# A change to a kernel

A Trainium2 kernel in Tile. Each change is traced through the code before it is run; then its result is given, and at the end why.

## The inputs

From the reference program:

~~~python
D_MODEL = 1024
BATCH = 1
SEQ = 512
DEPTH = 1
DEC_BATCH = 1
DEC_SEQ = 1024
PAST_LEN = 128
HEAD_DIM = 64
MIX_WIDTH = D_MODEL
ATTN_HEADS = (MIX_WIDTH // 2) // HEAD_DIM
ATTN_WIDTH = ATTN_HEADS * HEAD_DIM
GLA_HEADS = (MIX_WIDTH - ATTN_WIDTH) // HEAD_DIM
GLA_DV = HEAD_DIM
GLA_DK = HEAD_DIM // 2
GLA_KW = GLA_HEADS * GLA_DK
GLA_VW = GLA_HEADS * GLA_DV
GATE_RANK = 16
GATE_TAU = 16.0
GLA_CHUNK = 32
DIL_PAIRS = ((128, 1), (512, 4), (2048, 16))
D_FF = ((8 * D_MODEL // 3 + 127) // 128) * 128
CONV_WIDTH = 3
EPS = 1e-6
NEG = -1e30
IN_SIZES = (ATTN_WIDTH, ATTN_WIDTH, ATTN_WIDTH, GLA_KW, GLA_KW, GLA_VW, GLA_VW, GATE_RANK)
IN_WIDTH = sum(IN_SIZES)
IN_OFFSETS = [int(v) for v in np.cumsum(IN_SIZES)[:-1]]
kernel_name = "hybrid_dilated_gla_encoder"
_drawn_inputs = setup_inputs
def setup_inputs(seed: int = 0) -> dict:
    key = jax.random.key(seed)
    ks = jax.random.split(key, 20)
    nrm = lambda k, shape, s: jax.random.normal(k, shape, jnp.float32) * s
    gain = lambda k, shape: 1.0 + 0.05 * jax.random.normal(k, shape, jnp.float32)
    return {
        "x_prompt": nrm(ks[0], (BATCH, SEQ, D_MODEL), 1.0),
        "x_sample": nrm(ks[1], (DEC_BATCH, DEC_SEQ, D_MODEL), 1.0),
        "norm_mix_pre": gain(ks[2], (DEPTH, D_MODEL)),
        "w_in": nrm(ks[3], (DEPTH, D_MODEL, IN_WIDTH), D_MODEL ** -0.5),
        "w_gate_fwd": nrm(ks[4], (DEPTH, GATE_RANK, GLA_KW), GATE_RANK ** -0.5),
        "b_gate_fwd": nrm(ks[5], (DEPTH, GLA_KW), 0.1),
        "w_gate_bwd": nrm(ks[6], (DEPTH, GATE_RANK, GLA_KW), GATE_RANK ** -0.5),
        "b_gate_bwd": nrm(ks[7], (DEPTH, GLA_KW), 0.1),
        "gla_norm": gain(ks[8], (DEPTH, GLA_DV)),
        "w_out": nrm(ks[9], (DEPTH, MIX_WIDTH, D_MODEL), MIX_WIDTH ** -0.5),
        "norm_mix_post": gain(ks[10], (DEPTH, D_MODEL)),
        "norm_ffn_pre": gain(ks[11], (DEPTH, D_MODEL)),
        "w_up": nrm(ks[12], (DEPTH, D_MODEL, 2 * D_FF), D_MODEL ** -0.5),
        "conv_w": nrm(ks[13], (DEPTH, CONV_WIDTH, D_FF), CONV_WIDTH ** -0.5),
        "conv_b": nrm(ks[14], (DEPTH, D_FF), 0.02),
        "w_down": nrm(ks[15], (DEPTH, D_FF, D_MODEL), D_FF ** -0.5),
        "norm_ffn_post": gain(ks[16], (DEPTH, D_MODEL)),
    }
def setup_inputs(seed=0):
    import zlib
    import numpy as np
    out = dict(_drawn_inputs(seed))
    spreads = {}
    factors = {'conv_b': 4.963}
    for name, (base, spread) in spreads.items():
        noise = np.random.default_rng([zlib.crc32(name.encode()), seed]).standard_normal(out[name].shape)
        drawn = base * np.exp(spread * noise) if base else spread * noise
        out[name] = __import__('jax').numpy.asarray(drawn.astype(out[name].dtype))
    for name, factor in factors.items():
        out[name] = (out[name] * factor).astype(out[name].dtype)
    return out
~~~

## The kernel

This version passes the check below. Parts that the changes do not touch are left out, as marked.

~~~python
from contextlib import ExitStack
import concourse.bass as bass
import concourse.tile as tile
from concourse import mybir
from concourse._compat import with_exitstack
F32 = mybir.dt.float32
F32R = mybir.dt.float32r
BF16 = mybir.dt.bfloat16
FP16 = mybir.dt.float16
U8 = mybir.dt.uint8
ACTF = mybir.ActivationFunctionType
ALU = mybir.AluOpType
PSUM = bass.MemoryType.PSUM
D = 1024
NK = D // 128
CH = 512
HEADS = 8
# ... lines 18 to 24 left out
PART = 2.0 ** -15
SEQS = ((0,), (1, 2))
O_Q, O_K, O_V, O_GQ, O_GK, O_GV, O_GR = 0, 512, 1024, 1536, 1792, 2048, 2560
def _run(gen):
    for _ in gen:
        pass
def _weave(main, side, n_main, n_side):
    at = done = 0
    for cost in main:
        at += cost
        while done < min(n_side, at * n_side / n_main):
            step = next(side, n_side)
            if step is None:
                break
            done += step
    _run(side)
def _pipeline(n, stages):
    for step in range(n + len(stages) - 1):
        for s in range(len(stages) - 1, -1, -1):
# ... lines 44 to 49 stand in the diff
        yield cost
    _run(side)
class _Weights:
    LOAD, SCALE, HI, LO = 1, 2, 3, 2
    def __init__(self, nc, pool, units, width):
        self.nc, self.pool, self.units, self.width = nc, pool, units, width
        self.raw, self.hi, self.parts = {}, {}, {}
        self.at = {"load": 0, "measure": 0, "hi": 0, "lo": 0}
        self.i = 0
        self.queue, self.full = [], []
    def _load(self, i):
        if i in self.raw:
            return
        w, k0, nk, c0, n, *kind = self.units[i]
        m = 2 if self.units[i + 1:i + 2] == [(w, k0 + nk, nk, c0, n, *kind)] else 1
        t = self.pool.tile([128, 2 * self.width], F32, name="w_raw", tag="w_raw", bufs=6)
        self.nc.sync.dma_start(out=t[:, :m * nk * n].rearrange("p (k n) -> p k n", n=n),
                               in_=w[k0 * 128:(k0 + m * nk) * 128, c0:c0 + n].rearrange("(k p) c -> p k c", p=128))
        for j in range(m):
            self.raw[i + j] = t[:, j * nk * n:(j + 1) * nk * n]
    def _measure(self, i):
        group, first = self.units[i][5:]
        if first and group.measure(self.raw[i]):
            self.full.append(group)
    def _finish(self):
        for group in self.full:
            group.finish()
        self.full.clear()
    def _hi(self, i):
        raw, group = self.raw[i], self.units[i][5]
        hi = self.pool.tile([128, self.width], F32R if group is None else FP16, name="w_hi", tag="w_hi", bufs=4)
        self.hi[i] = hi[:, :raw.shape[1]]
        self.nc.scalar.activation(out=self.hi[i], in_=raw, func=ACTF.Copy, scale=1.0 if group is None else group.scale)
    def _lo(self, i):
        raw, hi, group = self.raw[i], self.hi.pop(i), self.units[i][5]
        lo = self.pool.tile([128, self.width], F32R if group is None else FP16, name="w_lo", tag="w_lo", bufs=3)
        lo = lo[:, :raw.shape[1]]
        if group is None:
            self.nc.vector.tensor_tensor(out=lo, in0=raw, in1=hi.bitcast(F32), op=ALU.subtract)
        else:
            self.nc.vector.scalar_tensor_tensor(out=lo, in0=raw, scalar=group.scale, in1=hi,
                                                op0=ALU.mult, op1=ALU.subtract)
        self.parts[i] = tuple(t.rearrange("p (a n) -> p a n", a=self.units[i][2]) for t in (hi, lo))
    def later(self, steps, fn):
        self.queue.append((self.i + steps - 1, fn))
    def flush(self, upto=None):
        while True:
            due = [x for x in self.queue if upto is None or x[0] <= upto]
# ... lines 98 to 100 left out
            self.queue.remove(x)
            x[1]()
    def _upto(self, nm, fn, i):
        while self.at[nm] <= min(i, len(self.units) - 1):
            fn(self.at[nm])
            self.at[nm] += 1
    def ahead(self, i):
        end = min(i + self.HI + self.SCALE, len(self.units) - 1)
        if self.units[end][6]:
            while self.units[end + 1:end + 2] and self.units[end + 1][5] is self.units[end][5]:
# ... lines 111 to 120 stand in the diff
        self.i += 1
        return self.parts.pop(i)
@with_exitstack
def encoder(ctx, tc, xp, xs, n_pre, w_in, wg, g_gla, w_out, n_post, n_ffn_pre, w_up, conv, w_down,
            n_ffn_post, ident, cums, masks, nbias, miss_keys, yp, ys):
    nc = tc.nc
    X = [xp, xs[0:CH], xs[CH:2 * CH]]
    Y = [yp, ys[0:CH], ys[CH:2 * CH]]
    const = ctx.enter_context(tc.tile_pool(name="const", bufs=1))
    wpool = ctx.enter_context(tc.tile_pool(name="w", bufs=1))
    act0 = ctx.enter_context(tc.tile_pool(name="act0", bufs=1))
    act1 = ctx.enter_context(tc.tile_pool(name="act1", bufs=1))
    tmp = ctx.enter_context(tc.tile_pool(name="tmp", bufs=2))
    dense = [ctx.enter_context(tc.tile_pool(name="dense", bufs=4, space=PSUM))]
    spare = [ctx.enter_context(tc.tile_pool(name="spare", bufs=4, space=PSUM))]
    def bank(pool=spare):
        return pool[-1].tile([128, 512], F32, name="bank", tag="bank")
    LEN = [CH * len(cs) for cs in SEQS]
    QK = [[tc.dram_tile([2, 128, n], FP16, name=f"qk{i}_{m}") for m in range(8)] for i, n in enumerate(LEN)]
    GQK = [[tc.dram_tile([128, n], F32, name=f"gqk{i}_{m}") for m in range(4)] for i, n in enumerate(LEN)]
    V2 = [tc.dram_tile([HEADS, n, 2 * DH], FP16, name=f"v2{i}") for i, n in enumerate(LEN)]
    GV = [tc.dram_tile([n, 512], F32, name=f"gv{i}") for i, n in enumerate(LEN)]
    SG = [tc.dram_tile([n, 512], F32, name=f"sg{i}") for i, n in enumerate(LEN)]
# ... lines 144 to 147 left out
    idt = const.tile([128, 128], F32, name="idt")
    nc.sync.dma_start(out=idt, in_=ident)
    neg_half = const.tile([128, 8], F32, name="neg_half")
    nc.vector.memset(neg_half, -0.5)
    ones = const.tile([128, 128], F32, name="ones")
    nc.vector.memset(ones, 1.0)
    def power_of_two(t, src, scale):
        inv_sqrt(t, src, scale * 2.0 ** -30, 1e-36)
        bits = t.bitcast(mybir.dt.uint32)
        nc.vector.tensor_scalar(out=bits, in0=bits, scalar1=0x7F800000, scalar2=None, op0=ALU.bitwise_and)
    def times(out, a, b):
        nc.gpsimd.tensor_scalar(out=out, in0=a, scalar1=b, scalar2=None, op0=ALU.mult)
        return out
    class Rows:
        def __init__(self, nm):
            self.scale = const.tile([128, 1], F32, name=f"rows_{nm}")
        def set(self, gain):
            top = small()
            nc.vector.tensor_reduce(out=top, in_=gain, axis=mybir.AxisListType.X, op=ALU.max,
                                    apply_absolute_value=True)
            nc.vector.tensor_tensor(out=top, in0=top, in1=top, op=ALU.mult)
            power_of_two(self.scale, top, float(D))
# ... lines 170 to 176 stand in the diff
            if self.at == 0:
                self.sums = tmp.tile([128, 8], F32, name="sums", tag="sums", bufs=4)
            junk = wpool.tile([128, 2 * 272], BF16, name="w_junk", tag="w_junk", bufs=1)
            nc.scalar.activation(out=junk[:, :raw.shape[1]], in_=raw, func=ACTF.Square,
                                 accum_out=self.sums[:, self.at:self.at + 1])
            self.at += 1
            return self.at == self.n
        def finish(self):
            ps, total = bank(), small()
            nc.tensor.matmul(ps[:, 0:self.n], ones, self.sums[:, 0:self.n], start=True, stop=True)
            nc.vector.tensor_reduce(out=total, in_=ps[:, 0:self.n], axis=mybir.AxisListType.X, op=ALU.add)
            power_of_two(self.scale, total, 1.0)
            u = self.undo[:, 0:1]
            times(u, self.scale, self.rows.scale)
            nc.vector.reciprocal(out=u, in_=u)
            for i, x in enumerate(self.more):
# ... lines 193 to 203 stand in the diff
        nc.sync.dma_start(out=t, in_=src.unsqueeze(0).to_broadcast([128, D]))
        return t
    units = []
    def fm_units(w, c0, *kind):
        for k0 in range(0, NK, 4):
            units.append((w, k0, 4, c0, 128, *kind))
    FM = [O_Q + 128 * m for m in range(4)] + [O_K + 128 * m for m in range(4)] \
        + [O_GQ, O_GQ + 128, O_GK, O_GK + 128]
    FM_ORDER = [0, 4, 1, 5, 2, 6, 3, 7, 8, 9, 10, 11]
    TM = [(O_V, 256), (O_V + 256, 256), (O_GV, 256), (O_GV + 256, 256), (O_GR, 256), (O_GR + 256, 272)]
    G_FM = [Group(f"fm{i}", 4, r_pre, scores=i < 4) for i in range(6)]
    G_TM = [Group(f"tm{i}", 4, r_pre, (1.0 / PART / P_SCALE, None, 0.5)[i // 2]) for i in range(6)]
    G_UP = [Group(f"up{b}", 4, r_fpre, 0.5) for b in range(NFB)]
    GROUPS = [range(i, i + 3) for i in range(0, 18, 3)] + [range(18, 22)]
    ORDER = []
    for gi, g in enumerate(GROUPS):
        for j, b in enumerate(g):
            ORDER.append(("up", b))
            if j == 0 and gi:
                ORDER.append(("down", gi - 1))
    ORDER.append(("down", len(GROUPS) - 1))
    def units_fm(i0, i1, first):
        for i in range(i0, i1):
            fm_units(w_in, FM[FM_ORDER[i]], G_FM[i // 2], first)
    def units_tm(blocks, chunks, first):
        for j in blocks:
            c0, n = TM[j]
            for again in range(1 if n == 256 else chunks):
                for k0 in range(0, NK, 2):
                    units.append((w_in, k0, 2, c0, n, G_TM[j], first and not again))
    def units_outproj():
        for k0 in range(NK):
            for half in range(2):
                units.append((w_out, k0, 1, half * 512, 512, None, False))
    def units_ffn(order, n, first):
        for kind, i in order:
            if kind == "up":
                fm_units(w_up, i * 128, G_UP[i], first)
                fm_units(w_up, FF + i * 128, G_UP[i], first)
            else:
                for half in list(range(2)) * (n if i == len(GROUPS) - 1 else 1):
                    for k0 in GROUPS[i]:
                        units.append((w_down, k0, 1, half * 512, 512, None, False))
# ... lines 247 to 260 left out
    W = _Weights(nc, wpool, units, 2 * 272)
# ... lines 262 to 267 left out
    def split_psum(ps, hi, lo, scale=None):
        nc.scalar.activation(out=hi, in_=ps, func=ACTF.Copy, scale=1.0 if scale is None else scale)
        top = hi.bitcast(F32) if hi.dtype == F32R else hi
# ... lines 271 to 279 left out
        pool, bufs = xpool[-1]
# ... lines 281 to 286 left out
    def inv_rms(src):
        ss, r = small(), small()
# ... lines 289 to 294 left out
    def norm_T(tiles, gain, rows, dst, first=None):
        st = {}
        def load(i):
# ... lines 298 to 322 left out
    def store_fm(c, i, ps):
        seq, o0 = where(c)
# ... lines 325 to 335 left out
    def store_tm(c, j, t, ps):
        seq, o0 = where(c)
# ... lines 338 to 340 left out
        one = undo[:, 0:1]
# ... lines 342 to 352 left out
        else:
            c0 = (j - 4) * 256
# ... lines 355 to 369 left out
        for k0 in range(0, NK, 4):
# ... lines 371 to 384 left out
    def inproj_lead(chunks, n):
        ps = [[bank(dense) for _ in range(n)] for _ in chunks]
        ws = []
        for (c, hT), banks in zip(chunks, ps):
            for half in range(2):
                cols = slice(half * 256, (half + 1) * 256)
                for m in range(n):
                    for k0 in range(0, NK, 4):
                        if len(ws) < n * 2:
                            ws.append(W.next())
# ... lines 395 to 401 left out
    def inproj_tm(chunks, blocks):
        for j in blocks:
            n = TM[j][1]
            share = 2 if n == 256 else 1
            for todo in [chunks] if share == 2 else [[x] for x in chunks]:
                ps = []
                for k0 in range(0, NK, 2):
                    wh, wl = W.next()
                    ps = ps or [[bank(dense) for _ in range(4 // share)] for _ in todo]
# ... lines 411 to 420 left out
    def attention(seq):
        cs = SEQS[seq]
        T = CH * len(cs)
        nkt, nh = T // 128, len(cs)
        bw = 384 + T + 256
        first = [max(0, qt - 2) * 128 for qt in range(nkt)]
        nbuf = 2
# ... lines 428 to 451 stand in the diff
            def bias_ranges(qt, k0, k1):
                own = (qt + 1) * 128 if qt < 2 else 0
                if k0 < own:
                    e = min(k1, own)
                    yield k0, e, (0, 128)[qt] + k0
                    k0 = e
# ... lines 458 to 471 stand in the diff
                    st["m"] = miss
                t = st[h, qt]
                ps = st.pop((h, qt, k0))
# ... lines 475 to 481 stand in the diff
                    st[h, qt] = (t, m)
            def expo(h, qt):
# ... lines 484 to 493 stand in the diff
                kf = first[qt]
                rs = up.tile([128, 1], F32, name="rs", tag="rs", bufs=4)
                nc.vector.reciprocal(out=rs, in_=den)
                nc.gpsimd.tensor_scalar(out=rs, in0=rs, scalar1=P_SCALE, scalar2=None, op0=ALU.mult)
                n = T - kf
                p = up.tile([128, 2 * T], FP16, name="p", tag="p", bufs=3)
                nc.scalar.activation(out=p[:, 0:n], in_=t[:, kf:T], func=ACTF.Copy, scale=rs)
                st[h, qt] = (t, rs, p)
            def part_lo(h, qt):
                t, rs, p = st[h, qt]
                kf = first[qt]
                n = T - kf
                nc.vector.scalar_tensor_tensor(out=p[:, n:2 * n], in0=t[:, kf:T], scalar=rs, in1=p[:, 0:n],
                                               op0=ALU.mult, op1=ALU.subtract)
                st[h, qt] = p
            def turn(h, qt):
                if qt % 2 == 0:
                    pts[h, qt // 2] = up.tile([128, 2 * nkt, 256], FP16, name="pt", tag="pt", bufs=3)
                o = (qt % 2) * 128
                nb = nkt - first[qt] // 128
                nc.sync.dma_start_transpose(out=pts[h, qt // 2][:, 0:2 * nb, o:o + 128],
                                            in_=st.pop((h, qt))[:, 0:2 * nb * 128])
            def turned(pt, qp, s, kt, n):
                k0, k1 = (first[2 * qp + i] // 128 for i in range(2))
                a = s * (nkt - k0) + kt - k0
                if n == 128:
                    return pt[:, a, 0:128]
                b = s * (nkt - k1) + kt - k1
# ... lines 522 to 526 left out
            def pv(h, qp):
                v = vs[h]
                pt = pts.pop((h, qp))
                ps = bank()
                k0 = first[2 * qp + 1] // 128
                todo = [(kt, 256) for kt in range(k0, nkt)]
# ... lines 533 to 538 left out
                pvs[h, qp] = ps
            def out(h, qp):
                ps = pvs.pop((h, qp))
                a = up.tile([DH, 256], F32, name="oa", tag="oa")
                o2 = up.tile([DH, 2, 256], F32R, name="o2", tag="o2")
                undo = G_TM[h // 4].undo
                nc.scalar.activation(out=a, in_=ps[DH:128, :256], func=ACTF.Copy, scale=undo[DH:128, 1:2])
                nc.vector.scalar_tensor_tensor(out=a, in0=ps[0:DH, :256], scalar=undo[0:DH, 1:2], in1=a,
                                               op0=ALU.mult, op1=ALU.add)
                nc.scalar.activation(out=o2[:, 0], in_=a, func=ACTF.Copy)
# ... lines 549 to 551 left out
                                  in_=o2.bitcast(F32))
            steps = []
            for h in range(HEADS):
                for qt in range(nkt):
                    n = T - first[qt]
                    w = n if n <= CH else n // 2
                    for k0 in range(first[qt], T, w):
                        steps.append((h, qt, k0, k0 + w, k0 + w == T))
# ... lines 560 to 565 stand in the diff
            ends = {max(i for i, x in enumerate(steps) if x[0] == h): h + nbuf for h in range(HEADS - nbuf)}
            for i in range(len(steps) + 12):
                for lag, fn, kind in reversed(stages):
                    if not 0 <= i - lag < len(steps):
                        continue
                    x = steps[i - lag]
                    if kind == "piece":
                        fn(*x)
                    elif x[4] and kind == "tile":
                        fn(x[0], x[1])
                    elif x[4] and x[1] % 2:
# ... lines 577 to 582 stand in the diff
                        yield None
                    load(h)
                if i - 9 in ends:
                    load_v(ends[i - 9])
                yield True
    def gates(seq):
        with tc.tile_pool(name=f"gg{seq}", bufs=1, side="right", reuse_waits="tile") as sm:
            wgt = sm.tile([RANK + 1, 512], F32, name="wgt", tag="wgt")
            nc.sync.dma_start(out=wgt, in_=wg.rearrange("r b d f -> r (b d f)"))
            for ci in range(len(SEQS[seq])):
                tok = slice(ci * CH, (ci + 1) * CH)
                lr = sm.tile([128, 4, RANK], F32, name="lr", tag="lr")
                lrT = sm.tile([32, CH], F32, name="lrT", tag="lrT")
                nc.sync.dma_start(out=lr, in_=LR[seq][tok].rearrange("(t p) r -> p t r", p=128))
                nc.gpsimd.memset(lrT, 1.0)
                yield 1
                b = bank()
# ... lines 600 to 606 left out
                for t in range(4):
                    z = bank()
# ... lines 609 to 611 left out
                    nc.scalar.activation(out=e[:, t], in_=z, func=ACTF.Abs)
                    nc.scalar.activation(out=e[:, t], in_=e[:, t], func=ACTF.Exp, scale=-1.0)
                yield 1
                nc.scalar.activation(out=e, in_=e, func=ACTF.Ln, bias=1.0)
# ... lines 616 to 619 left out
                nc.sync.dma_start(out=LA[seq][tok].rearrange("(t p) f -> p t f", p=128), in_=m)
                yield 1
    def gla(seq, hb):
        cs = SEQS[seq]
        T = CH * len(cs)
        nt, ncq = T // 128, T // 64
        with ExitStack() as es:
            big = es.enter_context(tc.tile_pool(name=f"gb{seq}{hb}", bufs=1, side="right", reuse_waits="tile"))
            qin = big.tile([128, nt, 2, 128], F32, name="qin")
            kin = big.tile([128, nt, 2, 128], F32, name="kin")
            U = big.tile([128, 2 * ncq, 64], F32, name="u")
            R = big.tile([128, 2 * ncq, 64], F32, name="r")
# ... lines 632 to 635 left out
            with tc.tile_pool(name=f"gs{seq}{hb}", bufs=1, side="right", reuse_waits="tile") as sm:
                for ci, c in enumerate(cs):
                    t0, tok = 4 * ci, slice(ci * CH, (ci + 1) * CH)
# ... lines 639 to 641 left out
                    gv = sm.tile([128, 4, 256], F32, name="gv", tag="gv")
# ... lines 643 to 665 left out
                    for t in range(4):
                        s4 = sb[t].rearrange("p (d x) -> p d x", d=2)
# ... lines 668 to 671 left out
                    for d in range(2):
                        nc.vector.scalar_tensor_tensor(out=qin[:, t0:t0 + 4, d], in0=gq, scalar=DK ** -0.5,
                                                       in1=ep[:, :, d], op0=ALU.mult, op1=ALU.mult)
                        nc.vector.tensor_tensor(out=kin[:, t0:t0 + 4, d], in0=gk, in1=en[:, :, d], op=ALU.mult)
                    yield True
                    kb = [bank(), bank()]
                    for t in range(4):
                        for d in range(2):
                            o = t % 2 * 256 + d * 128
                            nc.tensor.transpose(kb[t // 2][:, o:o + 128], kin[:, t0 + t, d, :], idt)
                    yield True
                    kt = sm.tile([128, 4, 256], F32, name="kt", tag="kt")
                    for i in range(2):
                        nc.scalar.activation(out=kt[:, 2 * i:2 * i + 2], func=ACTF.Copy,
                                             in_=kb[i].rearrange("p (t x) -> p t x", t=2))
                    yield True
                    ub = [bank(), bank()]
                    for t in range(4):
                        for q in range(2):
                            pr = slice(q * 64, (q + 1) * 64)
                            for d in range(2):
                                o = slice((2 * t + d) * 64, (2 * t + d + 1) * 64)
                                for h in range(4):
                                    nc.tensor.matmul(ub[q][h * 32:(h + 1) * 32, o],
                                                     kt[pr, t, d * 128 + h * 32:d * 128 + (h + 1) * 32],
                                                     gv[pr, t, h * 64:(h + 1) * 64], start=True, stop=True)
                        yield True
                    for q in range(2):
                        src = ub[q].rearrange("p (t d v) -> p t d v", t=4, d=2)
                        for d in range(2):
                            i0 = d * ncq + 2 * t0 + q
                            nc.scalar.activation(out=U[:, i0:i0 + 7:2], in_=src[:, :, d], func=ACTF.Copy)
# ... lines 704 to 707 left out
            nc.scalar.activation(out=pair, in_=pair, func=ACTF.Exp, scale=1.0 / 16)
            dec = pair.rearrange("p d n -> p (d n)")
            yield True
            with tc.tile_pool(name=f"go{seq}{hb}", bufs=2, side="right", reuse_waits="tile") as sm:
                q = both(U, 0)
                for s in range(n):
                    j = 2 * n - 1 - s
                    nc.vector.tensor_tensor(out=both(R, s + 1), in0=q, op=ALU.mult,
                                            in1=dec[:, s:j + 1:j - s].unsqueeze(2).to_broadcast([128, 2, 64]))
                    if s < n - 1:
                        q = sm.tile([128, 2, 64], F32, name="qs", tag="qs")
                        nc.vector.tensor_tensor(out=q, in0=both(R, s + 1), in1=both(U, s + 1), op=ALU.add)
# ... lines 720 to 782 stand in the diff
                    for j in range(2):
                        for t in range(2):
                            nc.tensor.transpose(b[:, (2 * j + t) * 128:(2 * j + t + 1) * 128],
                                                onf[:, t, j * 128:(j + 1) * 128], idt)
                    yield True
                    m2 = sm.tile([128, 2, 2, 256], F32R, name="m2", tag="m2")
                    split_psum(b.rearrange("p (j t) -> p j t", j=2), m2[:, 0], m2[:, 1])
                    f0 = 512 + hb * 256
# ... lines 791 to 796 stand in the diff
        parts = [gates(seq), gla(seq, 0), gla(seq, 1)]
        for part in parts:
            for _ in part:
                yield gla_step
    def load_mix(c, pool, bufs):
        for k in range(NK):
            t = pool.tile([128, 2, CH], F32R, name="mix", tag="mix", bufs=bufs)
            nc.sync.dma_start(out=t.bitcast(F32), in_=MX[c][:, k * 128:(k + 1) * 128, :].rearrange("s p t -> p s t"))
            yield t
    class Post:
        def __init__(self, t, y, gain, res, dst, x=None):
            self.t, self.y, self.gain, self.res, self.dst, self.x = t, y, gain, res, dst, x
            self.ss = []
        def half(self, i):
            y = self.y[:, i * 512:(i + 1) * 512]
            self.ss.append(small())
            square_sum(y, self.ss[i])
            nc.vector.tensor_tensor(out=y, in0=y, in1=self.gain[:, i * 512:(i + 1) * 512], op=ALU.mult)
# ... lines 815 to 817 left out
            if res is None:
# ... lines 819 to 821 left out
            nc.gpsimd.tensor_tensor(out=r, in0=self.ss[0], in1=self.ss[1], op=ALU.add)
            inv_sqrt(r, r, 1.0 / D, EPS)
            for cols in (slice(0, 512), slice(512, 1024)):
                x = res[:, cols]
                nc.vector.scalar_tensor_tensor(out=x, in0=self.y[:, cols], scalar=r, in1=x, op0=ALU.mult, op1=ALU.add)
# ... lines 827 to 829 left out
    def outproj(c, mix, y, gain):
        posts = [Post(t, y[t], gain, X[c], X1[c]) for t in range(4)]
        ps = [[bank(pool) for _ in range(4)] for pool in (dense, spare)]
        for k, m in enumerate(mix):
            for half in range(2):
                wh, wl = W.next()
                for t in range(4):
                    mm3(ps[half][t], tuple(m[:, s, t * 128:(t + 1) * 128] for s in range(2)), (wh[:, 0, :], wl[:, 0, :]),
                        k == 0, k == NK - 1)
                    if k == NK - 1:
                        nc.scalar.activation(out=y[t][:, half * 512:(half + 1) * 512], in_=ps[half][t], func=ACTF.Copy)
# ... lines 841 to 847 left out
    class Mlp:
        def __init__(self, chunks, two, gain, spare=None):
# ... lines 850 to 852 left out
        def up(self, b):
# ... lines 854 to 875 left out
            c0 = (2.0 / 3.141592653589793) ** 0.5
# ... lines 877 to 907 left out
        def down(self, g):
# ... lines 909 to 916 left out
            for half, todo in passes:
                cols = slice(half * 512, (half + 1) * 512)
                ws = []
                for i in todo:
                    c, y = self.chunks[i][0], self.y[i]
                    ps = [bank(dense) for _ in range(4)]
                    def done(t):
                        if g == 0:
                            nc.scalar.activation(out=y[t][:, cols], in_=ps[t], func=ACTF.Copy)
# ... lines 926 to 935 left out
                    for ts in tiles:
                        for k, b in enumerate(blocks):
                            if k == len(ws):
                                ws.append(W.next())
# ... lines 940 to 945 left out
        def run(self, order):
            for kind, i in order:
                yield from (self.up(i) if kind == "up" else self.down(i))
    with ExitStack() as es:
        stage = es.enter_context(tc.tile_pool(name="stage", bufs=2))
        xpool.append((stage, 3))
        h1, h2 = act_pair(act0, "a"), act_pair(act1, "b")
        g_pre = []
# ... lines 954 to 960 stand in the diff
            yield from inproj_tm([(1, h1), (2, h2)], (0, 1))
        _weave(main1(), norm_T(x_tiles(2), g_pre, r_pre, h2), 3, 8)
        gg = stage.tile([128, 512], F32, name="gg", tag="gg", bufs=1)
        nc.sync.dma_start(out=gg.rearrange("p (h v) -> p h v", h=HEADS),
                          in_=g_gla.unsqueeze(0).unsqueeze(0).to_broadcast([128, HEADS, DH]))
        cf = stage.tile([128, 264], F32, name="cf", tag="stg", bufs=3)
        cm = const.tile([128, 2, 132], F32R, name="cm")
        nc.sync.dma_start(out=cf, in_=cums.rearrange("p d n -> p (d n)"))
        nc.vector.tensor_copy(out=cm.rearrange("p d n -> p (d n)"), in_=cf)
        ph_sb = const.tile([128, 96], F32, name="ph_sb")
        nc.sync.dma_start(out=ph_sb, in_=miss_keys)
        diag2 = const.tile([128, 64], F32, name="diag2")
        nc.sync.dma_start(out=diag2, in_=masks[:, 0])
        after_mask = const.tile([128, 64], U8, name="after_mask")
        mf = stage.tile([128, 64], F32, name="mf", tag="stg", bufs=3)
        nc.sync.dma_start(out=mf, in_=masks[:, 1])
        nc.vector.tensor_copy(out=after_mask, in_=mf)
        cvt = const.tile([128, NFB, 4], F32, name="cvt")
        nc.sync.dma_start(out=cvt, in_=conv)
        h0 = []
        def main2():
            yield from inproj_fm([(1, h1), (2, h2)], range(2, 12))
            yield from inproj_tm([(1, h1), (2, h2)], range(2, 5))
            yield from inproj_tm([(1, h1)], (5,))
            h0.append(act_pair(act0, "a"))
            yield from _along(inproj_tm([(2, h2)], (5,)), norm_T(x_tiles(0), g_pre, r_pre, h0[0]))
            yield from inproj_fm([(0, h0[0])], range(12))
            yield from inproj_tm([(0, h0[0])], (4, 5))
        box = {}
        def side2():
            yield from mixers(1, 2.33, 0.55)
            box["act2"] = ctx.enter_context(tc.tile_pool(name="act2", bufs=1, side="right", reuse_waits="tile"))
            box["mx"] = es.enter_context(tc.tile_pool(name="mx", bufs=1, side="right", reuse_waits="tile"))
            box["mix"] = list(load_mix(1, box["mx"], 8))
        _weave(main2(), side2(), 100, 399)
        W.flush()
# ... lines 997 to 1003 left out
        def norms():
            yield from norm_T(own_tiles(1), [g_fpre], r_fpre, hA)
# ... lines 1006 to 1010 left out
    with tc.tile_pool(name="y1", bufs=1) as ypool1, tc.tile_pool(name="y2", bufs=1) as ypool2, \
            tc.tile_pool(name="f", bufs=1) as fpool, tc.tile_pool(name="two", bufs=2) as two:
# ... lines 1013 to 1032 left out
def _tables():
# ... lines 1034 to 1037 left out
    for i in range(128):
        c0, m = i // 64 * 64, i // 64 * 64 + 32
# ... lines 1040 to 1053 left out
    def table(q, d):
        mult = (d <= 64) & (d >= np.where(q < 64, 0, -64))
        mult = mult.astype(np.int64) + ((d % 4 == 0) & (d <= 256) & (d >= np.where(q < 256, 0, -256)))
        mult = mult + ((d % 16 == 0) & (d >= 0))
# ... lines 1058 to 1062 left out
    miss = []
# ... lines 1064 to 1073 left out
def kernel(**inputs):
# ... lines 1075 to 1082 left out
    ident, cums, masks, nbias, miss = _tables()
# ... lines 1084 to 1092 left out
    for name, v in args:
        v = np.ascontiguousarray(v)
        arrays[f"in_{name}_dram"] = v
        aps.append(nc.dram_tensor(f"in_{name}_dram", v.shape, mybir.dt.from_np(v.dtype), kind="ExternalInput").ap())
    for i, n in enumerate((CH, 2 * CH)):
        aps.append(nc.dram_tensor(f"out_{i}_dram", (n, D), F32, kind="ExternalOutput").ap())
# ... lines 1099 to 1103 left out
~~~

## The check

Each version is built for the chip and then run in the instruction-level simulator with its race detector on. The run must end, and the outputs must be finite and agree with the reference within bounds. A version can fail by a data race, a semaphore race, a deadlock, NaN or inf, wrong values, a read of memory that it has not written, or a refusal by the build. The simulator fills memory that was never written with NaN and refuses most reads of bytes that still belong to an earlier tile. Tile gives a tile its slot at its first write; tiles of one tag take their slots in the order in which the code first writes them, while other ready work may be reordered; a deadlock over slots is found when the kernel is built. The race detector takes semaphore waits and drains, with what follows from them, as order. Queue order serves between TensorE's matmuls and transposes, except in the row-tile case below; on another engine it does not order a compute instruction's write after an earlier compute instruction's read, whatever the distance. It also counts as data races, when nothing orders them, two engines on one PSUM bank and 32-partition quadrant, reads included; two matmuls from different row tiles of one tiling mode into one bank and quadrant; and two Pool instructions in which different Q7 cores both read or both write the same 16 partitions, the cores being counted from each operand's start partition. A wait on an engine's compute instruction covers its earlier compute instructions. Most reads of SBUF or PSUM bytes last written under another tensor's name are refused, padding included.

## Change 1, to the kernel above

~~~diff
--- before.py
+++ after.py
@@ -44,6 +44,17 @@
             if 0 <= step - s < n:
                 stages[s](step - s)
         yield True
+def _stagger(items, lag):
+    live, n = [], 0
+    while live or items:
+        if items and n % lag == 0 and len(live) < 2:
+            live.append(items.pop(0))
+        n += 1
+        for x in list(live):
+            if next(x, None) is None:
+                live.remove(x)
+            else:
+                yield True
 def _along(main, side):
     for cost in main:
         next(side, None)
@@ -111,10 +122,17 @@
                 end += 1
         self._upto("load", self._load, end + self.LOAD)
         self._upto("measure", self._measure, end)
+    def start(self):
+        n = self.units[0][5].n
+        self._upto("load", self._load, n - 1)
+        self._upto("measure", self._measure, n - 1)
+        self._finish()
     def next(self):
         i = self.i
         self.flush(i)
         self._finish()
+        if i == 0:
+            self.ahead(0)
         self._upto("hi", self._hi, i + self.HI)
         self._upto("lo", self._lo, i + self.LO)
         self.ahead(i + 1)
@@ -170,7 +188,7 @@
     class Group:
         def __init__(self, nm, n, rows, *more, scores=False):
             self.n, self.rows, self.more, self.at = n, rows, more, 0
-            self.scores = const.tile([128, 3], F32, name=f"scores_{nm}") if scores else None
+            self.scores = const.tile([128, 2], F32, name=f"scores_{nm}") if scores else None
             self.scale = const.tile([128, 1], F32, name=f"up_{nm}")
             self.undo = const.tile([128, 1 + len(more)], F32, name=f"undo_{nm}")
         def measure(self, raw):
@@ -193,11 +211,9 @@
                 if x is not None:
                     times(self.undo[:, 1 + i:2 + i], u, x)
             if self.scores is not None:
-                c = [self.scores[:, i:i + 1] for i in range(3)]
-                times(c[0], u, u)
-                times(c[0], c[0], PART ** -2 / 8.0)
-                times(c[1], c[0], -1.0)
-                nc.vector.reciprocal(out=c[2], in_=c[0])
+                c = [self.scores[:, i:i + 1] for i in range(2)]
+                nc.gpsimd.tensor_scalar(out=c[0], in0=u, scalar1=u, scalar2=PART ** -2 / 8.0, op0=ALU.mult, op1=ALU.mult)
+                nc.vector.reciprocal(out=c[1], in_=c[0])
     r_pre, r_fpre = Rows("pre"), Rows("fpre")
     def gain_row(pool, src, tag):
         t = pool.tile([128, D], F32, name=tag, tag=tag, bufs=1)
@@ -428,24 +444,23 @@
         with ExitStack() as es:
             hp = es.enter_context(tc.tile_pool(name=f"ah{seq}", bufs=nbuf, side="right", reuse_waits="tile"))
             up = es.enter_context(tc.tile_pool(name=f"au{seq}", bufs=2, side="right", reuse_waits="tile"))
-            heads, vs, st, pts, pvs = {}, {}, {}, {}, {}
+            heads, vs, st, pts, pvs, tables = {}, {}, {}, {}, {}, []
             def load(h):
                 bias = hp.tile([128, bw], F32, name="bias", tag="bias")
                 nc.sync.dma_start(out=bias, in_=nbias[h, :, 0:bw])
                 qs = hp.tile([128, T], FP16, name="qs", tag="qs")
                 kk = hp.tile([128, 2, T], FP16, name="kk", tag="kk")
-                unit = G_FM[h // 2].scores[:, 2:3]
-                nc.gpsimd.tensor_scalar(out=bias, in0=bias, scalar1=unit, scalar2=3e38, op0=ALU.mult, op1=ALU.min)
-                miss = hp.tile([128, nkt], F32, name="miss", tag="miss")
-                m0 = seq * 32 + h * nkt
-                nc.gpsimd.tensor_scalar(out=miss, in0=ph_sb[:, m0:m0 + nkt], scalar1=unit, scalar2=3e38,
-                                        op0=ALU.mult, op1=ALU.min)
+                unit = G_FM[h // 2].scores[:, 1:2]
+                def scale(c0, c1):
+                    nc.gpsimd.tensor_scalar(out=bias[:, c0:c1], in0=bias[:, c0:c1], scalar1=unit, scalar2=3e38,
+                                            op0=ALU.mult, op1=ALU.min)
+                tables.extend(lambda c0=c0: scale(c0, min(c0 + 128, bw)) for c0 in range(0, bw, 128))
                 r = slice(h % 2 * DH, (h % 2 + 1) * DH)
                 nc.sync.dma_start(out=qs, in_=QK[seq][h // 2][:, r, :])
                 for s in range(2):
                     nc.sync.dma_start(out=kk[s * DH:(s + 1) * DH],
                                       in_=QK[seq][4 + h // 2][:, r, :].rearrange("s p t -> p s t"))
-                heads[h] = (bias, qs, kk, miss)
+                heads[h] = (bias, qs, kk)
             def load_v(h):
                 vs[h] = hp.tile([128, nkt, 2 * DH], FP16, name="v", tag="v")
                 nc.sync.dma_start(out=vs[h], in_=V2[seq][h].rearrange("(t p) d -> p t d", p=128))
@@ -458,14 +473,15 @@
                 if k0 < k1:
                     yield k0, k1, 384 + k0 - qt * 128 + 256
             def scores(h, qt, k0, k1, last):
-                _, qs, kk, _ = heads[h]
+                _, qs, kk = heads[h]
                 ps = bank()
                 q = qs[:, qt * 128:(qt + 1) * 128]
                 nc.tensor.matmul(ps[:, :k1 - k0], q, kk[:, 0, k0:k1], start=True, stop=False)
                 nc.tensor.matmul(ps[:, :k1 - k0], q, kk[:, 1, k0:k1], start=False, stop=True)
                 st[h, qt, k0] = ps
             def reduce(h, qt, k0, k1, last):
-                bias, miss = heads[h][0], heads[h][3][:, qt:qt + 1]
+                bias = heads[h][0]
+                miss = ph_sb[:, seq * 32 + h * nkt + qt:seq * 32 + h * nkt + qt + 1]
                 if k0 == first[qt]:
                     st[h, qt] = up.tile([128, T + 1], F32, name="t", tag="t", bufs=1 + nh)
                     nc.gpsimd.tensor_copy(out=st[h, qt][:, T:T + 1], in_=miss)
@@ -475,7 +491,8 @@
                 for a, b, col in bias_ranges(qt, k0, k1):
                     m = up.tile([128, 1], F32, name="m", tag="m", bufs=8)
                     nc.vector.tensor_tensor_reduce(
-                        out=t[:, a:b], in0=ps[:, a - k0:b - k0], in1=bias[:, col:col + b - a], scale=1.0,
+                        out=t[:, a:b], in0=ps[:, a - k0:b - k0], in1=bias[:, col:col + b - a],
+                        scale=G_FM[h // 2].scores[:, 0:1],
                         scalar=st["m"], op0=ALU.add, op1=ALU.min, accum_out=m)
                     st["m"] = m
                 if last:
@@ -484,10 +501,7 @@
                 t, m = st[h, qt]
                 kf = first[qt]
                 den = up.tile([128, 1], F32, name="den", tag="den", bufs=4)
-                s = G_FM[h // 2].scores
-                top = times(up.tile([128, 1], F32, name="top", tag="top", bufs=4), m, s[:, 0:1])
-                nc.scalar.activation(out=t[:, kf:], in_=t[:, kf:], func=ACTF.Exp, scale=s[:, 1:2], bias=top,
-                                     accum_out=den)
+                nc.scalar.activation(out=t[:, kf:], in_=t[:, kf:], func=ACTF.Exp, scale=-1.0, bias=m, accum_out=den)
                 st[h, qt] = (t, den)
             def part_hi(h, qt):
                 t, den = st[h, qt]
@@ -560,6 +574,8 @@
             for h in range(nbuf):
                 load(h)
                 load_v(h)
+                while tables:
+                    tables.pop(0)()
             yield True
             stages = [(1, reduce, "piece"), (2, expo, "tile"), (3, part_hi, "tile"), (4, part_lo, "tile"),
                       (5, turn, "tile"), (9, pv, "pair"), (11, out, "pair")]
@@ -577,6 +593,9 @@
                         fn(x[0], x[1] // 2)
                 if i < len(steps):
                     scores(*steps[i])
+                for _ in range(-(-bw // 128 * HEADS // len(steps)) + 1):
+                    if tables:
+                        tables.pop(0)()
                 if i - 1 in ends:
                     h = ends[i - 1]
                     while not {(c, m) for c in cs for m in (h // 2, 4 + h // 2)} <= stored:
@@ -720,63 +739,64 @@
                     if s % 4 == 3:
                         yield True
                 yield True
-                for t0 in range(0, nt, 2):
+                def output(t0):
                     c, r0 = cs[t0 // 4], t0 % 4 * 128
                     gv = sm.tile([128, 2, 256], F32, name="gv", tag="gv")
                     sg = sm.tile([128, 2, 256], F32, name="sg", tag="sg")
                     for x, src in ((gv, GV), (sg, SG)):
                         nc.sync.dma_start(out=x, in_=src[seq][t0 * 128:t0 * 128 + 256, hb * 256:(hb + 1) * 256].rearrange(
                             "(t p) v -> p t v", p=128))
-                    ab = [bank() for _ in range(4)]
+                    ab = [bank() for _ in range(2)]
                     for t in range(2):
                         for d in range(2):
-                            o = slice((2 * t + d) * 64, (2 * t + d + 1) * 64)
                             for q in range(2):
                                 tok = slice(q * 64, (q + 1) * 64)
                                 for h in range(4):
                                     hr = slice(h * 32, (h + 1) * 32)
-                                    nc.tensor.matmul(ab[h][tok, o], kin[hr, t0 + t, d, tok], qin[hr, t0 + t, d, tok],
-                                                     start=True, stop=True)
+                                    o = (h % 2 * 4 + 2 * t + d) * 64
+                                    nc.tensor.matmul(ab[h // 2][tok, o:o + 64], kin[hr, t0 + t, d, tok],
+                                                     qin[hr, t0 + t, d, tok], start=True, stop=True)
                             yield True
                     s = sm.tile([128, 2, 4, 64], F32, name="asum", tag="asum")
-                    for h in range(4):
-                        s4 = ab[h][:, 0:256].rearrange("p (t d i) -> p t d i", t=2, d=2)
-                        nc.vector.tensor_tensor(out=s[:, :, h], in0=s4[:, :, 0], op=ALU.mult,
-                                                in1=diag2.unsqueeze(1).to_broadcast([128, 2, 64]))
-                        nc.vector.copy_predicated(s[:, :, h], after_mask.unsqueeze(1).to_broadcast([128, 2, 64]),
-                                                  s4[:, :, 1])
-                    yield True
-                    ob = [bank() for _ in range(4)]
+                    for i in range(2):
+                        s4 = ab[i].rearrange("p (h t d i) -> p h t d i", h=2, t=2, d=2)
+                        o = s[:, :, 2 * i:2 * i + 2].rearrange("p t h i -> p h t i")
+                        masks4 = [x.unsqueeze(1).unsqueeze(1).to_broadcast([128, 2, 2, 64]) for x in (diag2, after_mask)]
+                        nc.vector.tensor_tensor(out=o, in0=s4[:, :, :, 0], in1=masks4[0], op=ALU.mult)
+                        nc.vector.copy_predicated(o, masks4[1], s4[:, :, :, 1])
+                    yield True
+                    ob = [bank() for _ in range(2)]
                     for t in range(2):
                         for q in range(2):
                             tok = slice(q * 64, (q + 1) * 64)
                             ci = 2 * (t0 + t) + q
                             dirs = [(0, ci)] * (ci > 0) + [(1, ncq + ci)] * (ci < ncq - 1)
+                            o = [ob[h // 2][tok, (h % 2 * 2 + t) * 64:(h % 2 * 2 + t + 1) * 64] for h in range(4)]
                             for h in range(4):
-                                nc.tensor.matmul(ob[h][tok, t * 64:(t + 1) * 64], s[tok, t, h, :],
-                                                 gv[tok, t, h * 64:(h + 1) * 64], start=True, stop=False)
+                                nc.tensor.matmul(o[h], s[tok, t, h, :], gv[tok, t, h * 64:(h + 1) * 64],
+                                                 start=h % 2 == 0, stop=False)
                             for i, (d, x) in enumerate(dirs):
                                 for h in range(4):
                                     hr = slice(h * 32, (h + 1) * 32)
-                                    nc.tensor.matmul(ob[h][tok, t * 64:(t + 1) * 64], qin[hr, t0 + t, d, tok],
-                                                     R[hr, x, :], start=False, stop=i == len(dirs) - 1)
+                                    nc.tensor.matmul(o[h], qin[hr, t0 + t, d, tok], R[hr, x, :], start=False,
+                                                     stop=i == len(dirs) - 1 and h % 2 == 1)
                             yield True
                     sq = sm.tile([128, 2, 4, 64], F32, name="sq", tag="sq", bufs=1)
                     on = sm.tile([128, 2, 4, 64], F32, name="on", tag="on")
                     ss = sm.tile([128, 8], F32, name="gss", tag="gss")
-                    o4 = [ob[h][:, 0:128].rearrange("p (t v) -> p t v", t=2) for h in range(4)]
-                    for h in range(4):
-                        nc.scalar.activation(out=sq[:, :, h], in_=o4[h], func=ACTF.Square)
+                    for i in range(2):
+                        o4 = ob[i][:, 0:256].rearrange("p (h t v) -> p t h v", h=2, t=2)
+                        h2 = slice(2 * i, 2 * i + 2)
+                        nc.scalar.activation(out=sq[:, :, h2], in_=o4, func=ACTF.Square)
+                        nc.vector.tensor_tensor(out=on[:, :, h2], in0=o4, op=ALU.mult,
+                                                in1=sg[:, :, 2 * i * 64:(2 * i + 2) * 64].rearrange("p t (h v) -> p t h v", h=2))
                     yield True
                     nc.vector.tensor_reduce(out=ss, in_=sq.rearrange("p t h v -> p (t h) v"),
                                             axis=mybir.AxisListType.X, op=ALU.add)
                     inv_sqrt(ss, ss, 4.0 / DH, 4.0 * EPS)
                     yield True
-                    for t in range(2):
-                        for h in range(4):
-                            nc.vector.scalar_tensor_tensor(
-                                out=on[:, t, h], in0=o4[h][:, t], scalar=ss[:, 4 * t + h:4 * t + h + 1],
-                                in1=sg[:, t, h * 64:(h + 1) * 64], op0=ALU.mult, op1=ALU.mult)
+                    flat = on.rearrange("p t h v -> p (t h) v")
+                    nc.vector.tensor_tensor(out=flat, in0=flat, in1=ss.unsqueeze(2).to_broadcast([128, 8, 64]), op=ALU.mult)
                     yield True
                     b = bank()
                     onf = on.rearrange("p t h v -> p t (h v)")
@@ -791,6 +811,7 @@
                     for x in range(2):
                         nc.sync.dma_start(in_=m2[:, x].bitcast(F32), out=MX[c][x, f0:f0 + 256, r0:r0 + 256].rearrange(
                             "(j p) t -> p j t", p=128))
+                yield from _stagger([output(t0) for t0 in range(0, nt, 2)], 6)
     def mixers(seq, attention_step, gla_step):
         for x in attention(seq):
             yield x and attention_step
@@ -954,7 +975,7 @@
         def first():
             g_pre.append(gain_row(stage, n_pre, "g0"))
             r_pre.set(g_pre[0])
-            W.ahead(0)
+            W.start()
         _run(norm_T(x_tiles(1), g_pre, r_pre, h1, first))
         def main1():
             yield from inproj_lead([(1, h1), (2, h2)], 2)
~~~

### Trace

1. The diff, hunk by hunk.
- `_stagger`: new generator; it runs at most two items, interleaved.
- `_Weights.start` and the `i == 0` branch of `next`: the first group is measured and finished early.
- `Group.scores`: shape [128, 2]; one GpSimd `tensor_scalar` with pointer `u` and an immediate; the reciprocal goes to column 1.
- `load`: bias scaling is deferred to `tables` in 128-column pieces; tile `miss` is removed.
- `scores`, `reduce`: `miss` is read from `ph_sb`; the `scale` of `tensor_tensor_reduce` becomes `scores[:, 0:1]`.
- `expo`: tag `top` is removed; `scale=-1.0, bias=m`.
- Prologue and step loop: `tables` is drained.
- `output(t0)`: `ab` and `ob` go from 4 banks to 2, two heads per bank; new `start`/`stop` flags; wider instructions on `s`, `sq`, `on`.
- `_stagger([...], 6)` drives the outputs; tags in `sm` with `bufs=2`, `sq` with `bufs=1`.
- `first()` calls `W.start()`.

2. `W.start`. `G_FM[0]` has n = 4, and `fm_units` gives two units per block, so units 0 to 3 form the group if `units_fm(0, ...)` comes first; lines 247 to 260 are left out. Units (w, 0, 4, c0) and (w, 4, 4, c0) pair in `_load`, so two `w_raw` slots of 6 are used. Is `rows.scale` written before `finish` reads it? `r_pre.set(g_pre[0])` stands one line above `W.start()`. `next` at `i == 0` calls `ahead(0)`, and `_upto` resumes at index 4 for both load and measure, so nothing is measured twice.

3. Softmax arithmetic. Let c0 be `scores[:, 0:1]`. Before: bias times 1/c0, t = ps + bias, m the minimum seeded with miss/c0, then exp(-c0·t + c0·m). After: the bias is still scaled by 1/c0, now column 1. If the instruction computes (in0 + in1)·scale, then t' = c0·t, the seed is the unscaled `ph_sb` value, and exp(-t' + m') is the same quantity. Where `scale` applies, and whether it may be a pointer beside the pointer `scalar=st["m"]`, the Trainium skill does not say; both scalars are fp32. `ph_sb` is loaded before `side2` runs. This point stays open as a possible refusal or wrong value.

4. Deferred scaling. Sequence 1: T = 1024, bw = 1664, 13 pieces. Steps per head: `first` = 0, 0, 0, 128, 256, 384, 512, 640 gives n = 1024, 1024, 1024, 896, 768, 640, 512, 384, so 6·2 + 2 = 14 steps and 112 in all. The count: -bw // 128 = -13, times 8 = -104, // 112 = -1, negated 1, plus 1 = 2 pieces per step. Head 0 ends at step 13, head 2 is loaded at i = 14, its pieces run at i = 15 to 21, and its first `reduce` is at i = 29. Sequence 0: bw = 1152, 9 pieces, 4 steps per head, 32 steps: -72 // 32 = -3, so 4 per step. Head 2 is loaded at i = 4, scaled at i = 5, 6, 7, and first reduced at i = 9. Last trip: head 7 is loaded at i = 24, scaled by i = 27, reduced from i = 29. Each lambda binds its own `scale` and `c0`. Every table is scaled before its first read.

5. `ab` matmuls. The operands are `kin[hr, ...]` and `qin[hr, ...]` with `hr = slice(h * 32, (h + 1) * 32)`, so K = 32. The Trainium skill, "TensorE: Matmul & The Clock Gate", states that the row position of a tile follows the start partition of the operands in SBUF. Heads 0 to 3 therefore use row tiles 0, 32, 64, 96. First trip, t = 0, d = 0, q = 0:
- h = 0: `ab[0][0:64, 0:64]`, row tile 0.
- h = 1: o = 4·64 = 256, `ab[0][0:64, 256:320]`, row tile 32.
- h = 2: `ab[1][0:64, 0:64]`, row tile 64.
- h = 3: `ab[1][0:64, 256:320]`, row tile 96.

Last trip, t = 1, d = 1, q = 1: h = 0 writes `ab[0][64:128, 192:256]`, h = 1 writes `ab[0][64:128, 448:512]`. The indices stay within 512 and `p (h t d i)` reads them back correctly.

6. Do h = 0 and h = 1 collide? Both write bank `ab[0]`, quadrants 0 and 1, back to back, in the same 32-row by 64-column mode, from different row tiles. The old `ab[h]` gave each row tile a bank of its own. The Trainium skill, "PSUM — Partial Sum Buffer", states that different row tiles may not access one bank at the same time, that software must synchronise them, and that disjoint columns of the same bank and quadrant still collide. The loop body holds only the matmul; no wait or drain stands between the two. The columns are disjoint, and Tile gives two TensorE instructions queue order only. The only order between them is that of the TensorE queue, and the check excludes queue order across row tiles. The pair is a data race, in the first `output(0)` of `gla(1, 0)`, on every schedule.

7. `ob` accumulation. For t = 0, q = 0: h = 0 writes `ob[0][0:64, 0:64]` with start, clearing the bits of quadrants 0 and 1; h = 1 writes columns 128:192 without start, finds clear bits and overwrites. Both read `s[tok]` at the same start partition, one row tile. With ci = 0, `dirs` holds the backward term alone, which adds on set bits. At t = 1 the start clears bits only; the finished t = 0 columns keep their data. The flags give correct sums. The `dirs` matmuls use `qin[hr]` and `R[hr]`, so h = 0 and h = 1 again write one bank and quadrant from row tiles 0 and 32: a second instance of step 6, met later.

8. Evacuation. `Square` on ScalarE and `tensor_tensor` on VectorE both read `ob[i]`; Tile serialises two engines on one bank of a tile. Each vector instruction has one PSUM input. `ss` in order (t h) matches `flat`. The operands `s4[:, :, :, 0]` and `o` have three free dims; whether `copy_predicated` takes that with a broadcast mask, the Trainium skill does not say. The local `h2` is confined to `output`.

9. Stagger and slots. An output has 4 + 1 + 4 + 1 + 1 + 1 + 1 = 13 yields. Item A starts at n = 0, B at n = 6. A: `ab` rounds 0 to 3, read at 4; `ob` 5 to 8, read at 9; `b` at 12, read at 13. B: `ab` 6 to 9, read at 10; `ob` 11 to 14. At most 4 of the 4 `spare` banks are live, and each reader is traced before the slot is wanted again. `sq`: A writes at 9 and reads at 10, B writes at 15. A leaves at round 13, C enters at n = 18, so two slots serve `gv` and `sg`. Banks that the woven main stream takes from `spare` lie partly in lines left out; the printed lines show no cycle.

10. Weighing. A refusal of the pointer `scale` (step 3) or of the wider predicated copy (step 8) would come first but is only possible, as is a slot deadlock from step 9. The collision of step 6 is certain on every schedule, ahead of its repeat in step 7. The forecast is a data race on bank `ab[0]` between row tiles 0 and 32.

Verdict before the run: it fails with a data race (chance of passing: 4 in 100).

### Result

The version failed with a data race.

~~~text
PsumBankConflict: PSUM bank conflict (core 0): PE WRITE(bank_5912) and the earlier PE WRITE(bank_5912) both use PSUM bank 5, partitions 0-31, and nothing orders them: the earlier instruction is PE instruction #5557 and engine PE is only synchronized with PE instructions through #5488. PSUM collision: two Tensor Engine matmuls from different row tiles (stationary operands at SBUF partitions 0 and 32, tiling mode 32x64) write the same PSUM bank quadrant (partitions 0-63 and 0-63) without ordering. The PE array runs different row tiles of one tiling mode concurrently; on trn2 this is NRT error 1004 (PSUM_COLLISION) at 4 or more fp32 columns per matmul and silently wrong sums at 1-2 columns.
Prior Instruction I-5914 :  PE Matmult out=[dt.float32@bank_5912_set:[[512, 64], [1, 64]]] in=[dt.float32@qin_5488_set:[[2048, 32], [1, 64]], dt.float32@kin_5489_set:[[2048, 32], [1, 64]]] start_tensor_calc=True stop_tensor_calc=True tile_size=(32, 64) tile_position=(0, 0) 
Current Instruction I-5915 :  PE Matmult out=[dt.float32@bank_5912_set+256:[[512, 64], [1, 64]]] in=[dt.float32@qin_5488_set+65536:[[2048, 32], [1, 64]], dt.float32@kin_5489_set+65536:[[2048, 32], [1, 64]]] start_tensor_calc=True stop_tensor_calc=True tile_size=(32, 64) tile_position=(32, 0) 
~~~

## Trying a fix

Step 6 found it: the message's PE #5557 (I-5914) and I-5915 are its h = 0 and h = 1 writes of `ab[0]`, from SBUF partitions 0 and 32 in mode 32x64. The cure tried here gives each head's 32-row tile its own bank. Step 7's `ob` repeat needs the same cure, with flags and readers per head.

~~~diff
--- before.py
+++ after.py
@@ -747,5 +747,5 @@
                         nc.sync.dma_start(out=x, in_=src[seq][t0 * 128:t0 * 128 + 256, hb * 256:(hb + 1) * 256].rearrange(
                             "(t p) v -> p t v", p=128))
-                    ab = [bank() for _ in range(2)]
+                    ab = [bank() for _ in range(4)]
                     for t in range(2):
                         for d in range(2):
@@ -754,17 +754,17 @@
                                 for h in range(4):
                                     hr = slice(h * 32, (h + 1) * 32)
-                                    o = (h % 2 * 4 + 2 * t + d) * 64
-                                    nc.tensor.matmul(ab[h // 2][tok, o:o + 64], kin[hr, t0 + t, d, tok],
+                                    o = (2 * t + d) * 64
+                                    nc.tensor.matmul(ab[h][tok, o:o + 64], kin[hr, t0 + t, d, tok],
                                                      qin[hr, t0 + t, d, tok], start=True, stop=True)
                             yield True
                     s = sm.tile([128, 2, 4, 64], F32, name="asum", tag="asum")
-                    for i in range(2):
-                        s4 = ab[i].rearrange("p (h t d i) -> p h t d i", h=2, t=2, d=2)
-                        o = s[:, :, 2 * i:2 * i + 2].rearrange("p t h i -> p h t i")
-                        masks4 = [x.unsqueeze(1).unsqueeze(1).to_broadcast([128, 2, 2, 64]) for x in (diag2, after_mask)]
-                        nc.vector.tensor_tensor(out=o, in0=s4[:, :, :, 0], in1=masks4[0], op=ALU.mult)
-                        nc.vector.copy_predicated(o, masks4[1], s4[:, :, :, 1])
-                    yield True
-                    ob = [bank() for _ in range(2)]
+                    for h in range(4):
+                        s4 = ab[h][:, 0:256].rearrange("p (t d i) -> p t d i", t=2, d=2)
+                        nc.vector.tensor_tensor(out=s[:, :, h], in0=s4[:, :, 0], op=ALU.mult,
+                                                in1=diag2.unsqueeze(1).to_broadcast([128, 2, 64]))
+                        nc.vector.copy_predicated(s[:, :, h], after_mask.unsqueeze(1).to_broadcast([128, 2, 64]),
+                                                  s4[:, :, 1])
+                    yield True
+                    ob = [bank() for _ in range(4)]
                     for t in range(2):
                         for q in range(2):
@@ -772,23 +772,22 @@
                             ci = 2 * (t0 + t) + q
                             dirs = [(0, ci)] * (ci > 0) + [(1, ncq + ci)] * (ci < ncq - 1)
-                            o = [ob[h // 2][tok, (h % 2 * 2 + t) * 64:(h % 2 * 2 + t + 1) * 64] for h in range(4)]
+                            o = [ob[h][tok, t * 64:(t + 1) * 64] for h in range(4)]
                             for h in range(4):
                                 nc.tensor.matmul(o[h], s[tok, t, h, :], gv[tok, t, h * 64:(h + 1) * 64],
-                                                 start=h % 2 == 0, stop=False)
+                                                 start=True, stop=False)
                             for i, (d, x) in enumerate(dirs):
                                 for h in range(4):
                                     hr = slice(h * 32, (h + 1) * 32)
                                     nc.tensor.matmul(o[h], qin[hr, t0 + t, d, tok], R[hr, x, :], start=False,
-                                                     stop=i == len(dirs) - 1 and h % 2 == 1)
+                                                     stop=i == len(dirs) - 1)
                             yield True
                     sq = sm.tile([128, 2, 4, 64], F32, name="sq", tag="sq", bufs=1)
                     on = sm.tile([128, 2, 4, 64], F32, name="on", tag="on")
                     ss = sm.tile([128, 8], F32, name="gss", tag="gss")
-                    for i in range(2):
-                        o4 = ob[i][:, 0:256].rearrange("p (h t v) -> p t h v", h=2, t=2)
-                        h2 = slice(2 * i, 2 * i + 2)
-                        nc.scalar.activation(out=sq[:, :, h2], in_=o4, func=ACTF.Square)
-                        nc.vector.tensor_tensor(out=on[:, :, h2], in0=o4, op=ALU.mult,
-                                                in1=sg[:, :, 2 * i * 64:(2 * i + 2) * 64].rearrange("p t (h v) -> p t h v", h=2))
+                    for h in range(4):
+                        o4 = ob[h][:, 0:128].rearrange("p (t v) -> p t v", t=2)
+                        nc.scalar.activation(out=sq[:, :, h], in_=o4, func=ACTF.Square)
+                        nc.vector.tensor_tensor(out=on[:, :, h], in0=o4, op=ALU.mult,
+                                                in1=sg[:, :, h * 64:(h + 1) * 64])
                     yield True
                     nc.vector.tensor_reduce(out=ss, in_=sq.rearrange("p t h v -> p (t h) v"),
~~~

Every 32-row tile now writes only its head's bank in `ab` and `ob`, so both conflicts close. The new risk is slots: item B asks for four `spare` banks in round 6 while item A holds four until round 9. A's remaining matmuls and readers need no later bank, so the scheduler can run them first and no cycle appears. Wrong values from the pointer `scale`, or an error in later code, could still show; a pass is likelier than not. Chance of passing: 77 in 100.

The patched version passed the check.

The run confirms that a bank for each head in `ab` and `ob` ends the conflict, and that the build finds no slot deadlock with `_stagger` kept; the patched version was not run on a chip. Item A does need a later bank, `b` in round 12, which now waits for item B's `ob` readers of round 15; those readers do not need `b`, so no cycle closes. The patch cures the fault. It gives up the packing of two heads into a bank and the wider instructions on PSUM, and makes the second item's `ab` wait for the first item's `ob`. No run tested the `ob` hunks alone.

## Why change 1 failed

The rule is the one that step 6 states. Error 1004 was measured on trn2 at 4 or more fp32 columns per matmul, and these matmuls write 64, so a chip would be harmed too (not run). Before the change the `hr` operands were the same, and `ab[h]` from `range(4)` kept the row tiles in separate banks.

The trace in hindsight. Steps 5 and 6 decided the verdict, and the message confirms their tile positions and offset. The counts of step 4 (112 and 32 steps, 2 and 4 pieces per step) and the 13 yields of step 9 recount correctly. The patched version keeps `W.start()`, the pointer `scale` and `tables`, so the question left open in step 3 is settled in the simulator, and what steps 2 and 4 expected held there. The failing version built, so the refusals feared in steps 3 and 8 and the slot deadlock of step 9 did not occur. The shared-bank flags of step 7 and the wider predicated copy of step 8 have no confirmed values, because the patched version replaces both; it keeps the wide multiply on `flat`, which passed. Steps 2 and 9 rested partly on left-out lines.

To carry over. When a change packs the outputs of several matmuls into one PSUM bank, list the SBUF start partition of each matmul's operands. Matmuls from different row tiles of one tiling mode that write one bank and quadrant can collide even at disjoint columns, unless a wait or a drain orders them.
